# A change to a kernel

A Trainium2 kernel in Tile. Each change is traced through the code before it is run; then its result is given, and at the end why.

## The inputs

From the reference program:

~~~python
D_MODEL = 1024
BATCH = 1
SEQ = 2048
DEPTH = 1
HEAD_DIM = 64
N_SLOTS = 8
GROUP_PATTERNS = ((128, 1), (512, 4), (2048, 16))
N_ATTN_GROUPS = len(GROUP_PATTERNS)
ATTN_WIDTH = N_SLOTS * HEAD_DIM
QKV_WIDTH = N_ATTN_GROUPS * ATTN_WIDTH
BLOCK = 128
SSM_WIDTH = 512
SSM_GROUP = 16
SSM_GROUPS = SSM_WIDTH // SSM_GROUP
SSM_STATE = 64
DT_MIN = 1e-3
DT_MAX = 1e-1
N_BRANCHES = 2
D_IN = 3 * QKV_WIDTH + ATTN_WIDTH + 2 * SSM_WIDTH + N_BRANCHES * D_MODEL
DEEPNORM_ALPHA = (2.0 * DEPTH) ** 0.25
DEEPNORM_BETA = (8.0 * DEPTH) ** -0.25
LN_EPS = 1e-5
kernel_name = "hybrid_dilated_attn_s5_gated_deepnorm"
_drawn_inputs = setup_inputs
def setup_inputs(seed: int = 0) -> dict:
    key = jax.random.key(seed)
    ks = jax.random.split(key, 20)
    f32 = jnp.float32
    def nrm(k, shape, scale):
        return jax.random.normal(k, shape, f32) * scale
    x = jax.random.normal(ks[0], (BATCH, SEQ, D_MODEL), f32)
    w_in = nrm(ks[1], (DEPTH, D_MODEL, D_IN), D_MODEL ** -0.5)
    w_in = w_in.at[:, :, 2 * QKV_WIDTH:3 * QKV_WIDTH].multiply(DEEPNORM_BETA)
    lam_re = -0.5 + nrm(ks[2], (DEPTH, SSM_GROUPS, SSM_STATE), 0.01)
    lam_im = (math.pi * jnp.arange(SSM_STATE, dtype=f32))[None, None, :] + nrm(ks[3], (DEPTH, SSM_GROUPS, SSM_STATE), 0.01)
    log_dt = jax.random.uniform(ks[4], (DEPTH, SSM_GROUPS), f32, math.log(DT_MIN), math.log(DT_MAX))
    b_re = nrm(ks[5], (DEPTH, SSM_GROUPS, SSM_STATE, SSM_GROUP), (2.0 * SSM_GROUP) ** -0.5)
    b_im = nrm(ks[6], (DEPTH, SSM_GROUPS, SSM_STATE, SSM_GROUP), (2.0 * SSM_GROUP) ** -0.5)
    c_re = nrm(ks[7], (DEPTH, SSM_GROUPS, SSM_GROUP, SSM_STATE), (2.0 * SSM_STATE) ** -0.5)
    c_im = nrm(ks[8], (DEPTH, SSM_GROUPS, SSM_GROUP, SSM_STATE), (2.0 * SSM_STATE) ** -0.5)
    d_skip = nrm(ks[9], (DEPTH, SSM_WIDTH), 1.0)
    w_glu = nrm(ks[10], (DEPTH, SSM_WIDTH, SSM_WIDTH), SSM_WIDTH ** -0.5)
    b_glu = nrm(ks[11], (DEPTH, SSM_WIDTH), 0.01)
    w_attn_up = nrm(ks[12], (DEPTH, ATTN_WIDTH, D_MODEL), ATTN_WIDTH ** -0.5)
    w_ssm_up = nrm(ks[13], (DEPTH, SSM_WIDTH, D_MODEL), SSM_WIDTH ** -0.5)
    w_o = nrm(ks[14], (DEPTH, D_MODEL, D_MODEL), DEEPNORM_BETA * D_MODEL ** -0.5)
    ln_g = 1.0 + nrm(ks[15], (DEPTH, D_MODEL), 0.01)
    ln_b = nrm(ks[16], (DEPTH, D_MODEL), 0.01)
    return {"x": x, "w_in": w_in, "lam_re": lam_re, "lam_im": lam_im, "log_dt": log_dt,
            "b_re": b_re, "b_im": b_im, "c_re": c_re, "c_im": c_im, "d_skip": d_skip,
            "w_glu": w_glu, "b_glu": b_glu, "w_attn_up": w_attn_up, "w_ssm_up": w_ssm_up,
            "w_o": w_o, "ln_g": ln_g, "ln_b": ln_b}
def setup_inputs(seed=0):
    import zlib
    import numpy as np
    out = dict(_drawn_inputs(seed))
    spreads = {}
    factors = {'lam_re': 64.0,
     'lam_im': 64.0,
     'log_dt': 64.0,
     'b_re': 64.0,
     'b_im': 64.0,
     'c_re': 64.0,
     'c_im': 64.0,
     'w_glu': 3.421,
     'b_glu': 200.0,
     'ln_g': 187.772,
     'ln_b': 187.404}
    for name, (base, spread) in spreads.items():
        noise = np.random.default_rng([zlib.crc32(name.encode()), seed]).standard_normal(out[name].shape)
        drawn = base * np.exp(spread * noise) if base else spread * noise
        out[name] = __import__('jax').numpy.asarray(drawn.astype(out[name].dtype))
    for name, factor in factors.items():
        out[name] = (out[name] * factor).astype(out[name].dtype)
    return out
~~~

## The kernel

This version passes the check below. Parts that the changes do not touch are left out, as marked.

~~~python
import math
from contextlib import ExitStack
import numpy as np
import concourse.bass as bass
import concourse.tile as tile
from concourse import mybir
from concourse._compat import with_exitstack
F32 = mybir.dt.float32
F32R = mybir.dt.float32r
I32 = mybir.dt.int32
AF = mybir.ActivationFunctionType
OP = mybir.AluOpType
PSUM = bass.MemoryType.PSUM
DRAM = bass.MemoryType.DRAM
SEQ, DM = 2048, 1024
HALF = 1024
NPAIR = 4
DIL = (1, 4, 16)
ALPHA = 2.0 ** 0.25
LN_EPS = 1e-5
FAR = 3.0e34
S5_TOTAL = 320.0
GC = 4
def f32_parts(value, bits, count):
    parts, rest = [], value
    for _ in range(count - 1):
        m, e = math.frexp(rest)
        p = math.ldexp(round(math.ldexp(m, bits)), e - bits)
        parts.append(p)
        rest -= p
    parts.append(rest)
    return parts
@with_exitstack
def layer_kernel(ctx, tc, xT, xnat, w_in, w_up, w_glu, w_o, bglu, lng, lnb,
                 lam_re, lam_im, log_dt, b_re, b_im, c_re, c_im, dskip, ident_c, tabs_c, out):
    nc = tc.nc
    V, A, P, T, S = nc.vector, nc.scalar, nc.gpsimd, nc.tensor, nc.sync
    consts = ctx.enter_context(tc.tile_pool(name="consts", bufs=1))
    xpool = ctx.enter_context(tc.tile_pool(name="xpool", bufs=1))
    dram = ctx.enter_context(tc.tile_pool(name="dram", bufs=1, space=DRAM))
    psum = ctx.enter_context(tc.tile_pool(name="psum", bufs=1, space=PSUM))
    wp = ctx.enter_context(tc.tile_pool(name="wp", bufs=1))
    ctx.enter_context(tc.manual_schedule())
    ident = consts.tile([128, 128], F32, name="ident")
    S.dma_start(ident, ident_c)
    tabs = consts.tile([128, 2, 256], F32, name="tabs")
    S.dma_start(tabs, tabs_c)
    bgl = consts.tile([128, 4], F32, name="bgl")
    S.dma_start(bgl, bglu)
    def ps_tile(tag, bufs=1):
        return psum.tile([128, 512], F32, name=tag, tag=tag, bufs=bufs)
    uD = dram.tile([512, 16, 128], F32, name="uD")
    yD = dram.tile([512, 16, 128], F32, name="yD")
    attnD = [[dram.tile([128, HALF], F32, name=f"attnD{h}{p}") for p in range(NPAIR)] for h in range(2)]
    zsD = [[dram.tile([128, HALF], F32, name=f"zsD{h}{p}") for p in range(4)] for h in range(2)]
    gD = [[dram.tile([128, HALF], F32, name=f"gD{h}{d}") for d in range(16)] for h in range(2)]
    tabD = dram.tile([128, 1472], F32, name="tabD")
    statD = [[dram.tile([3, 2, 2, HALF], F32, name=f"statD{h}{p}") for p in range(NPAIR)] for h in range(2)]
    coefD = [[dram.tile([3, 2, HALF], F32, name=f"coefD{h}{p}") for p in range(NPAIR)] for h in range(2)]
    ncar = (1, 4, 8)
    carD = [[dram.tile([ncar[g], 128, 4, 128], F32, name=f"carD{p}{g}") for g in range(3)]
            for p in range(NPAIR)]
    X = {}
    def x_tiles(kt):
        X["h", kt] = xpool.tile([128, HALF], F32R, name=f"xh{kt}", tag=f"x{kt}")
        X["l", kt] = xpool.tile([128, HALF], F32R, name=f"xl{kt}", tag=f"x{8 + kt}")
        return X["h", kt], X["l", kt]
    def split_x(kt, raw):
        hi, lo = x_tiles(kt)
        A.copy(hi, raw)
        V.tensor_tensor(lo, raw, hi.bitcast(F32), op=OP.subtract)
    def first_x(pool):
        for kt in range(8):
            raw = pool.tile([128, HALF], F32, name="og", bufs=4)
            S.dma_start(raw, xT[0, kt])
            split_x(kt, raw)
            yield 1.0
    def next_x(h, last, raws):
        for kt, w in enumerate(last):
            yield w
            if kt:
                split_x(kt - 1, raws[kt - 1])
        split_x(7, raws[7])
    class Weights:
        def __init__(self, plan):
            self.plan, self.raws, self.splits, self.i = plan, [], [], 0
            self.open = False
        def fetch(self, upto):
            while len(self.raws) < min(upto, len(self.plan)):
                src = self.plan[len(self.raws)]
                n = src.shape[1]
                raw = wp.tile([128, HALF], F32, name="wraw", tag="wraw", bufs=2)
                A.dma_start(raw[:, :n], src)
                self.raws.append((raw, n))
        def split(self, upto):
            upto = min(upto, len(self.plan))
            self.fetch(upto)
            while len(self.splits) < upto:
                self.begin()
                self.finish()
        def begin(self):
            raw, n = self.raws[len(self.splits)]
            hi = wp.tile([128, HALF], F32R, name="whi", tag="whi", bufs=2)
            lo = wp.tile([128, HALF], F32R, name="wlo", tag="wlo", bufs=2)
            self.splits.append((hi, lo))
            self.part(0)
        def part(self, k):
            hi, lo = self.splits[-1]
            raw, n = self.raws[len(self.splits) - 1]
            c = slice(k * n // 2, (k + 1) * n // 2)
            A.copy(hi[:, c], raw[:, c])
            P.tensor_tensor(lo[:, c], raw[:, c], hi[:, c].bitcast(F32), op=OP.subtract)
            self.open = k == 0
        def finish(self):
            if self.open:
                self.part(1)
        def take(self):
            self.split(self.i + 1)
            self.finish()
            self.i += 1
            return self.splits[self.i - 1]
        def ahead(self):
            if len(self.splits) <= self.i < len(self.plan):
                self.fetch(self.i + 1)
                self.begin()
        def ahead2(self):
            self.finish()
            self.fetch(self.i + 2)
    def gemm(wts, nkt, mh, ml, evac, outer=False, w=None, k0=0):
        hi, lo = w or wts.take()
        last = 3 * nkt - 1
        lead = k0 == 0
        def mms(ps, t, kt):
            cols = slice(t * 512, (t + 1) * 512)
            wc = slice((k0 + kt) * 128, (k0 + kt + 1) * 128)
            for n, (w, m) in enumerate(((hi, mh), (hi, ml), (lo, mh))):
                T.matmul(ps, w[:, wc], m(kt)[:, cols], start=kt == 0 and n == 0, stop=3 * kt + n == last)
        if outer:
            ps = [ps_tile("proj", 2) for _ in range(2)]
# ... lines 140 to 150 left out
        for t in range(2):
            ps = ps_tile("proj", 2)
# ... lines 153 to 162 left out
            yield 6 * 0.216
    def xgemm(wts, evac, outer=False):
        return gemm(wts, 8, lambda k: X["h", k], lambda k: X["l", k], evac, outer)
    def interleave(bulk, bulk_total, side, side_total):
        b = s = 0.0
        import os
        bulk_on = side_on = True
        while bulk_on or side_on:
            if side_on and (not bulk_on or s / side_total <= b / bulk_total):
                try:
                    s += next(side)
                except StopIteration:
                    side_on = False
            else:
                try:
                    b += next(bulk)
                except StopIteration:
                    bulk_on = False
        print("ILV", b, bulk_total, s, side_total)
    def iter_until(gen, total):
        s = 0.0
        while s < total:
            w = next(gen)
            s += w
            yield w
    def with_load(load, use):
        wts.fetch(wts.i + 1)
        next(load)
        wts.split(wts.i + 1)
        next(load, None)
        for w in use:
            next(load, None)
            yield w
    def chain(gens):
        for g in gens:
            yield from g
    def gdst(ap, g, t):
        if g == 0:
            return ap.rearrange("c (n p) -> c p n", p=16)[:, 8 * t:8 * t + 8, :]
        if g == 1:
            return ap.rearrange("c (a n j) -> c j a n", a=4, j=4)[:, 2 * t:2 * t + 2]
        return ap[:, 512 * t:512 * t + 512]
    def gsrc(ap, g):
        if g == 0:
            return ap.rearrange("c (p n) -> c p n", p=8)
        if g == 1:
            return ap.rearrange("c (j a n) -> c j a n", j=2, a=4)
        return ap
    def gview(ap, g):
        if g == 0:
            return ap.rearrange("c (n p) -> c p n", p=16)
        if g == 1:
            return ap.rearrange("c (a n j) -> c j a n", a=4, j=4)
        return ap
    def pview(ap, g):
        if g == 0:
            return ap.rearrange("c (p n) -> c p n", p=16)
        if g == 1:
            return ap.rearrange("c (j a n) -> c j a n", j=4, a=4)
        return ap
    class Job:
        pass
    def job_proj(ap, wts, h, pair, g):
        j = Job()
        j.h, j.pair, j.g = h, pair, g
        j.QA = ap.tile([128, HALF], F32R, name="QA", bufs=2)
        j.QB = ap.tile([128, HALF], F32R, name="QB", bufs=2)
        j.QL = ap.tile([128, HALF], F32R, name="QL", bufs=2)
        j.KA = ap.tile([128, HALF], F32R, name="KA", bufs=2)
        j.KB = ap.tile([128, HALF], F32R, name="KB", bufs=2)
        j.VT = ap.tile([128, HALF], F32, name="VT", bufs=1)
        def ev_q(t, ps):
            a, b = ps[0:64], ps[64:128]
            A.copy(gdst(j.QA[0:64], g, t), gsrc(a, g))
            A.copy(gdst(j.QB[64:128], g, t), gsrc(b, g))
            V.tensor_tensor(gdst(j.QL[0:64], g, t), gsrc(a, g),
                            gdst(j.QA[0:64].bitcast(F32), g, t), op=OP.subtract)
            V.tensor_tensor(gdst(j.QL[64:128], g, t), gsrc(b, g),
                            gdst(j.QB[64:128].bitcast(F32), g, t), op=OP.subtract)
            if t == 1:
                S.dma_start(j.QA[64:128].bitcast(F32), j.QA[0:64].bitcast(F32))
                S.dma_start(j.QB[0:64].bitcast(F32), j.QB[64:128].bitcast(F32))
        def ev_k(t, ps):
            a, b = ps[0:64], ps[64:128]
            A.copy(gdst(j.KA[0:64], g, t), gsrc(a, g))
            A.copy(gdst(j.KB[64:128], g, t), gsrc(b, g))
            V.tensor_tensor(gdst(j.KA[64:128], g, t), gsrc(a, g),
                            gdst(j.KA[0:64].bitcast(F32), g, t), op=OP.subtract)
            V.tensor_tensor(gdst(j.KB[0:64], g, t), gsrc(b, g),
                            gdst(j.KB[64:128].bitcast(F32), g, t), op=OP.subtract)
        def ev_v(t, ps):
            A.copy(gdst(j.VT, g, t), gsrc(ps, g))
# ... lines 255 to 261 left out
    def fin(ap, h, pair):
        yield
        yield
        cst = ap.tile([128, 6, 16], F32, name="cst")
        S.dma_start(cst, bass.AP(tensor=statD[h][pair].tensor, offset=statD[h][pair].offset,
                                 ap=[[16, 128], [2 * HALF, 6], [1, 16]]))
        yield
        nm = cst.rearrange("q (g s) c -> q g s c", g=3)
        M = ap.tile([128, 16], F32, name="cM")
        e = ap.tile([128, 3, 16], F32, name="ce")
        d = ap.tile([128, 3, 16], F32, name="cd")
# ... lines 273 to 281 left out
        S.dma_start(bass.AP(tensor=coefD[h][pair].tensor, offset=coefD[h][pair].offset,
                            ap=[[16, 128], [2 * HALF, 3], [1, 16]]), e)
# ... lines 284 to 287 left out
        def load_coef(g):
            if last:
                cB[g] = ap.tile([128, HALF], F32, name="cB" + "012"[g], tag=("QA", "QB", "QL")[g], bufs=2)
            else:
                cB[g] = ap.tile([128, HALF], F32, name="cB")
            for s in range(2):
                S.dma_start(cB[g][64 * s:64 * s + 64],
                            bass.AP(tensor=coefD[h][pair].tensor,
                                    offset=coefD[h][pair].offset + (2 * g + s) * HALF,
                                    ap=[[0, 64], [1, HALF]]))
# ... lines 298 to 313 left out
        V.scalar_tensor_tensor(o[2], o[2], 4.0, zsil[pair], op0=OP.mult, op1=OP.mult)
# ... lines 315 to 318 left out
    def step_fin():
        for f in list(fins):
            if next(f, self_done) is self_done:
                fins.remove(f)
    def job_attn(ap, j):
        h, pair, g = j.h, j.pair, j.g
        r = DIL[g]
        bias = ap.tile([128, 2, 256], F32, name="bias")
# ... lines 327 to 329 left out
        VA = ap.tile([128, 8, 128], F32R, name="VA", tag="VA", bufs=2)
        VB = ap.tile([128, 8, 128], F32R, name="VB", tag="VB", bufs=2)
        def v_side(q):
            vt = ps_tile("tr", 2)
            for i in range(4):
                T.transpose(vt[:, i * 128:(i + 1) * 128], j.VT[:, (4 * q + i) * 128:(4 * q + i + 1) * 128], ident)
            v4 = vt.rearrange("k (i c) -> k i c", i=4)
            sl = slice(4 * q, 4 * q + 4)
            A.copy(VA[:, sl, 0:64], v4[:, :, 0:64])
            A.copy(VB[:, sl, 64:128], v4[:, :, 64:128])
            V.tensor_tensor(VA[:, sl, 64:128], v4[:, :, 0:64], VA[:, sl, 0:64].bitcast(F32), op=OP.subtract)
            V.tensor_tensor(VB[:, sl, 0:64], v4[:, :, 64:128], VB[:, sl, 64:128].bitcast(F32), op=OP.subtract)
        def save_car():
            keep = {0: slice(7, 8), 1: slice(1, 8, 2), 2: slice(0, 8)}[g]
            cd = carD[pair][g].rearrange("t k f c -> k t f c")
            S.dma_start(cd[:, :, 0], j.KA.bitcast(F32).rearrange("k (t c) -> k t c", c=128)[:, keep])
            S.dma_start(cd[:, :, 1], j.KB.bitcast(F32).rearrange("k (t c) -> k t c", c=128)[:, keep])
            S.dma_start(cd[:, :, 2], VA[:, keep].bitcast(F32))
            S.dma_start(cd[:, :, 3], VB[:, keep].bitcast(F32))
# ... lines 349 to 361 left out
        def load_car(i, what):
            if 0 <= i < 8 and prev[i] == "car":
                n = "kv".index(what)
                car[what, i] = ap.tile([128, 2, 128], F32R, name="car" + what, bufs=2)
                S.dma_start(car[what, i].bitcast(F32), carD[pair][g][car_idx[i]][:, 2 * n:2 * n + 2])
        st = ap.tile([128, 2, 2, 8], F32, name="st", bufs=2)
        PT = {}
        for w in "hl":
            PT[w] = ap.tile([128, 2, 6, 128], F32R, name="PT" + w)
        Sx, O = {}, {}
        KK = (j.KA, j.KB)
        QQ = (j.QA, j.QB)
        VV = (VA, VB)
        og[pair, g] = ap.tile([128, HALF], F32, name="og", bufs=4)
        def scol(i):
            return (i if g != 1 else (i % 2) * 4 + i // 2)
        def scores(i):
# ... lines 379 to 382 left out
                def mm(c0, n, k):
                    T.matmul(ps2[s][:, c0:c0 + n], QQ[s][:, qc], k, start=True, stop=False)
                    T.matmul(ps2[s][:, c0:c0 + n], j.QL[rows, qc], k[rows], start=False, stop=True)
# ... lines 386 to 392 left out
            sx = ap.tile([128, 2, 256], F32, name="Sx", bufs=2)
# ... lines 394 to 419 left out
        def pv(i):
# ... lines 421 to 442 left out
            if i % 4 == 3:
                ot = ap.tile([128, 512], F32, name="ot")
# ... lines 445 to 470 left out
        sr = ap.tile([32, 128], F32, name="sr")
# ... lines 472 to 497 left out
    def u_block(h, b, outer=False):
        def ev(t, ps):
            ut = wp.tile([128, 512], F32, name="th", tag="th", bufs=2)
            A.copy(ut, ps)
            S.dma_start(uD[b * 128:(b + 1) * 128, 8 * t:8 * t + 8, 64 * h:64 * h + 64],
                        ut.rearrange("c (p n) -> c p n", p=8))
        return xgemm(wts, ev, outer)
    def za_block(ap, pair):
        def ev(t, ps):
            if t == 0:
                zsil[pair] = ap.tile([128, HALF], F32, name="zs", bufs=1)
            zt = wp.tile([128, 512], F32, name="th", tag="th", bufs=2)
            A.activation(zt, ps, AF.Tanh, scale=0.5)
            V.scalar_tensor_tensor(zsil[pair][:, t * 512:(t + 1) * 512], zt, 1.0, ps, op0=OP.add, op1=OP.mult)
        return xgemm(wts, ev)
    def zs_block(h, b, outer=False):
        def ev(t, ps):
            zt = wp.tile([128, 512], F32, name="th", tag="th", bufs=2)
            A.activation(zt, ps, AF.Tanh, scale=0.5)
            V.scalar_tensor_tensor(zt, zt, 1.0, ps, op0=OP.add, op1=OP.mult)
            S.dma_start(zsD[h][b][:, t * 512:(t + 1) * 512], zt)
        return xgemm(wts, ev, outer)
    def gate_block(h, d, outer=False, early=False):
        box = {}
        def ev(t, ps):
            cols = slice(t * 512, (t + 1) * 512)
            if early:
                zt = wp.tile([128, 512], F32, name="th", tag="th", bufs=2)
                A.activation(zt, ps, AF.Tanh, scale=0.5)
                S.dma_start(gD[h][d][:, cols], zt)
                return
            if t == 0:
                box["g"] = gp.tile([128, HALF], F32, name="gt", tag=f"g{d % 4}")
            A.activation(box["g"][:, cols], ps, AF.Tanh, scale=0.5)
            if t == 1:
                S.dma_start(gD[h][d], box["g"])
# ... lines 534 to 548 left out
    wts = Weights(plan)
    def drain(g):
        for _ in g:
            pass
    BLK = 48 * 0.216
    G = 32
    def s5_tables(sp):
# ... lines 556 to 558 left out
        arena = [sp.tile([128, HALF], F32, name=n, tag=n, bufs=2) for n in ("VA", "VB") for _ in range(2)]
        used = [0] * 4
        def cut(n):
            i = min(k for k in range(4) if used[k] + n <= HALF)
            used[i] += n
            return arena[i][:, used[i] - n:used[i]]
        def cut3(k):
            return cut(G * k).rearrange("s (g k) -> s g k", g=G)
        def small():
            return cut(G)
        tmp = {}
        def tm(k):
            if k not in tmp:
                tmp[k] = small()
            return tmp[k]
# ... lines 574 to 578 left out
        def mul(o, a, b):
            V.tensor_tensor(o, a, b, op=OP.mult)
        def add(o, a, b):
            V.tensor_tensor(o, a, b, op=OP.add)
        def sub(o, a, b):
            V.tensor_tensor(o, a, b, op=OP.subtract)
        def ts(o, a, s1, op0, s2=None, op1=None):
            if s2 is None:
                V.tensor_scalar(o, a, s1, None, op0=op0)
            else:
                V.tensor_scalar(o, a, s1, s2, op0=op0, op1=op1)
        def rnd(o, a):
            ts(o, a, 12582912.0, OP.add)
            ts(o, o, 12582912.0, OP.subtract)
        def poly(o, r, cs):
            ts(o, r, cs[0], OP.mult, cs[1], OP.add)
            for c in cs[2:]:
                mul(o, o, r)
                ts(o, o, c, OP.add)
        ib = small().bitcast(I32)
        def pow2(o, k):
            ts(o, k, 127.0, OP.add, 8388608.0, OP.mult)
            V.tensor_copy(ib, o)
            V.tensor_copy(o, ib.bitcast(F32))
# ... lines 603 to 685 left out
        def cmul(dr, di, a_r, a_i, b_r, b_i, tt):
            mul(dr, a_r, b_r)
            mul(tt, a_i, b_i)
            sub(dr, dr, tt)
            mul(di, a_r, b_i)
            mul(tt, a_i, b_r)
            add(di, di, tt)
# ... lines 693 to 716 left out
        tk = cut(16)
# ... lines 718 to 727 left out
    def s5_views(sp):
        tab = sp.tile([128, 1472], F32, name="tab")
        s5_views.tab = tab
        q = lambda a, b: tab[:, a:b].rearrange("s (g k) -> s g k", g=G)
        return (q(0, 256), q(256, 512), q(512, 800), q(800, 1088),
                tab[:, 1088:1472].rearrange("s (g n w) -> s g n w", g=16, n=8))
    with tc.tile_pool(name="ap", bufs=1) as ap:
# ... lines 735 to 737 left out
        for h in range(2):
# ... lines 739 to 753 left out
            if h == 0:
                raws = []
                for kt, tag in enumerate(("QA", "QB", "QL", "KA", "KB", "VA", "VB", "og")):
                    raws.append(ap.tile([128, HALF], F32, name=f"xr{kt}", tag=tag, bufs=4 if tag == "og" else 2))
# ... lines 758 to 760 left out
                interleave(chain(zs[:3] + [next_x(1, zs[3], raws)]), 4 * BLK, part, 5.0)
        def tail():
            yield from pend
            while fins:
                step_fin()
                yield 1.0
        gates1 = [gate_block(1, d, d == 15, d < 2) for d in range(16)]
        interleave(chain([zs_block(1, b) for b in range(4)] + gates1[:2]), 6 * BLK, tail(), 34.0)
    gp = ctx.enter_context(tc.tile_pool(name="gp", bufs=1))
    def s5(sp):
        prm = {"dk": sp.tile([128, G], F32, name="p_dk")}
# ... lines 772 to 774 left out
        K0D = dram.tile([16, G, 240], F32, name="K0D")
        zt = sp.tile([16, 112], F32, name="zt0")
# ... lines 777 to 779 left out
        for nm in ("r0", "i0", "r1", "i1"):
            zb[nm] = sp.tile([128, 192], F32, name="zb" + nm)
            V.memset(zb[nm][:, 0:64], 0.0)
        def setup(c):
            g0 = c * GC
            gs = slice(g0, g0 + GC)
            E = sp.tile([128, GC, 8, 16], F32, name="E")
            E2 = sp.tile([128, GC, 9, 16], F32, name="E2", tag="E2")
            F = sp.tile([128, GC, 9, 16], F32, name="F", bufs=2)
            for nm, src in (("br", b_re), ("bi", b_im), ("cr", c_re), ("ci", c_im)):
                prm[nm] = sp.tile([128, GC, 16], F32, name="p_" + nm, bufs=2)
# ... lines 791 to 803 left out
            MI = sp.tile([128, GC, 128], F32, name="MI", bufs=2)
            MD = sp.tile([128, GC, 128], F32, name="MD", bufs=2)
            for q in range(GC // 4):
# ... lines 807 to 811 left out
                k0 = sp.tile([16, 4, 128], F32, name="k0")
# ... lines 813 to 830 left out
        def load_u(pg):
            if pg >= 16:
                return
            uT[pg] = sp.tile([128, 2, 2, 128], F32, name="uT", bufs=4)
            for i in range(2):
                ch = (2 * pg + i) * 16
                for hh in range(2):
                    S.dma_start(uT[pg][:, i, hh],
                                uD[ch:ch + 16, 8 * hh:8 * hh + 8].rearrange("c j n -> j c n"))
        mats = {}
        def setup_all():
            for c in range(G // GC):
                while c >= front[0] + 2:
                    yield None
                mats[c] = yield from setup(c)
        front = [0]
        st_gen = setup_all()
        def ensure(c):
            while c < G // GC and c not in mats:
                w = next(st_gen, None)
                yield w or 0.0
        def feed():
            w = next(st_gen, None)
            return w or 0.0
        BRI, XSt = {}, {}
        def part_a(pg):
            F, MI, MD = mats[2 * pg // GC]
            U = uT[pg]
# ... lines 859 to 862 left out
            BR = sp.tile([128, 2, 128], F32, name="BR", bufs=2)
            BI = sp.tile([128, 2, 128], F32, name="BI", bufs=2)
# ... lines 865 to 870 left out
        def part_b(pg):
            BR, BI = BRI[pg]
            sc = lambda n, w: ks[:, pg, n, w:w + 1]
            D = slice(64, 192)
            def stt(o, a, s, b):
                V.scalar_tensor_tensor(o, a, s, b, op0=OP.mult, op1=OP.add)
# ... lines 877 to 896 left out
            XS = sp.tile([128, 2, 2, 128], F32, name="XS", bufs=2)
# ... lines 898 to 910 left out
        def part_c(pg):
            F, MI, MD = mats[2 * pg // GC]
            U, XS = uT[pg], XSt[pg]
            Y = sp.tile([128, 2, 2, 128], F32, name="Y", bufs=1)
# ... lines 915 to 927 left out
        NP_ = G // 2
# ... lines 929 to 934 left out
        for pg in range(NP_ + 1):
            load_u(pg + 2)
            if pg < NP_:
# ... lines 938 to 943 left out
                for k, w in enumerate(b):
                    yield w
                    yield feed()
                    if k == 3 and pg:
                        part_c(pg - 1)
                        yield 1.7
            else:
                part_c(pg - 1)
                yield 1.7
    Y_ = {}
    def yprep(h, pool, tag, w, ring):
        c = math.sqrt(0.044715)
        def one(b):
            y = pool.tile([128, HALF], F32, name="ys", tag=f"{tag}{12 + b % ring}")
            S.dma_start(y, yD[b * 128:(b + 1) * 128, :, 64 * h:64 * h + 64])
            yield
            yield
            yield
            yf = pool.tile([128, HALF], F32, name=f"yf{b}", tag=f"{tag}{8 + b}")
            A.activation(yf, y, AF.Square, scale=c)
            yield
            V.scalar_tensor_tensor(yf, yf, 1.0, y, op0=OP.add, op1=OP.mult)
            yield
            A.activation(yf, yf, AF.Tanh, scale=math.sqrt(2.0 / math.pi))
            yield
            V.scalar_tensor_tensor(yf, yf, 1.0, y, op0=OP.add, op1=OP.mult)
            yield
            hi = pool.tile([128, HALF], F32R, name=f"yh{b}", tag=f"{tag}{b}")
            lo = pool.tile([128, HALF], F32R, name=f"yl{b}", tag=f"{tag}{4 + b}")
            A.activation(hi, yf, AF.Copy, scale=0.5)
            yield
            V.scalar_tensor_tensor(lo, yf, 0.5, hi.bitcast(F32), op0=OP.mult, op1=OP.subtract)
            Y_[h, b] = (hi, lo, yf)
        gens = [one(b) for b in range(4)]
        lag = 2 if ring == 4 else 4
        for k in range(10 + 3 * lag):
            for b in range(4):
                if k >= lag * b:
                    next(gens[b], None)
            yield w
    def stage_glu(h, sact, stile, zs):
        for e in range(4):
            box = {}
            def ev(t, ps):
                if t == 0:
                    box["hi"], box["lo"] = stile(e)
                cols = slice(t * 512, (t + 1) * 512)
                th = wp.tile([128, 512], F32, name="th", tag="th", bufs=2)
                A.activation(th, ps, AF.Tanh, scale=0.5, bias=bgl_h[:, e:e + 1])
                V.scalar_tensor_tensor(th, th, 1.0, Y_[h, e][2][:, cols], op0=OP.add, op1=OP.mult)
                V.tensor_tensor(th, th, zs[e][:, cols].bitcast(F32), op=OP.mult)
                A.copy(box["hi"][:, cols], th)
                V.tensor_tensor(box["lo"][:, cols], th, box["hi"][:, cols].bitcast(F32), op=OP.subtract)
                if t == 1:
                    sact.append((box["hi"], box["lo"]))
            if e % 2 == 0:
                w = wts.take()
            yield from gemm(wts, 4, lambda k: Y_[h, k][0], lambda k: Y_[h, k][1], ev, w=w, k0=4 * (e % 2))
    def load_act(h, act, atag, raws):
        for p in range(NPAIR):
            hi, lo = atag(2 * p, "ah"), atag(2 * p + 1, "al")
            A.copy(hi, raws[p])
            V.tensor_tensor(lo, raws[p], hi.bitcast(F32), op=OP.subtract)
            act.append((hi, lo))
            yield
    def stage_y(h, act, sact, mact, mtag, gtag, ring):
        lds = {}
        def load(d):
            if d < 8:
                lds[d] = gtag(2 * (d % ring)), gtag(2 * (d % ring) + 1)
                for i in range(2):
                    S.dma_start(lds[d][i], gD[h][8 * i + d])
        for d in range(ring):
            load(d)
        yield 0.0
        for d in range(8):
            w = wts.take()
            g = lds[d]
            m = mtag(2 * d, "mh"), mtag(2 * d + 1, "ml")
            for i, src in enumerate((act, sact)):
                for t in range(2):
                    cols = slice(t * 512, (t + 1) * 512)
                    ps = ps_tile("proj", 2)
                    for kt in range(4):
                        wc = slice((4 * i + kt) * 128, (4 * i + kt + 1) * 128)
                        for n, (a, b) in enumerate(((0, 0), (0, 1), (1, 0))):
                            T.matmul(ps, w[a][:, wc], src[kt][b][:, cols],
                                     start=kt == 0 and n == 0, stop=kt == 3 and n == 2)
                        if kt == 1:
                            yield 6 * 0.216
                            if (i, t) == (0, 0):
                                wts.ahead()
                            if (i, t) == (0, 1):
                                wts.ahead2()
                    V.scalar_tensor_tensor(g[i][:, cols], g[i][:, cols], 1.0, ps, op0=OP.add, op1=OP.mult)
                    if i:
                        V.tensor_tensor(g[1][:, cols], g[1][:, cols], g[0][:, cols], op=OP.add)
                        A.copy(m[0][:, cols], g[1][:, cols])
                        P.tensor_tensor(m[1][:, cols], g[1][:, cols], m[0][:, cols].bitcast(F32), op=OP.subtract)
                    yield 6 * 0.216
            mact.append(m)
            load(d + ring)
    bgl_h = consts.tile([128, 4], F32, name="bgl_h")
    V.tensor_scalar(bgl_h, bgl, 0.5, None, op0=OP.mult)
    def token_rows(ap_, h, tt):
        return ap_.rearrange("(n p) d -> p n d", p=16)[2 * tt:2 * tt + 2, 64 * h:64 * h + 64]
    LN = {}
    def load_ln():
        for i, (nm, src) in enumerate((("g", lng), ("b", lnb))):
            LN[nm] = gp.tile([128, DM], F32, name="ln" + nm, tag=f"a{i}")
            S.dma_start(LN[nm], bass.AP(tensor=src.tensor, offset=src.offset, ap=[[0, 128], [1, DM]]))
    HTAG = (("a2", "a3", "a4", "a5", "g0", "g1", "g2", "g3"),
            ("g0", "g1", "g2", "g3", "a2", "a3", "a4", "a5"))
    Hs, BS = {}, {}
    lnq = []
    def tick():
        while lnq:
            if next(lnq[0], self_done) is not self_done:
                return
            lnq.pop(0)
    def load_h(h, tts):
        for tt in tts:
            Hs[tt] = gp.tile([128, DM], F32, name=f"h{tt}", tag=HTAG[h][tt])
            BS[tt] = gp.tile([128, 4, 6], F32, name="bs", tag="bs", bufs=8)
            rows = token_rows(xnat, h, tt)
            for pp in range(2):
                S.dma_start(Hs[tt][64 * pp:64 * pp + 64], rows[pp])
    def stage_c(h, mact, final):
        banks = (("proj", 2), ("proj", 2), ("tr", 2), ("tr", 2), ("sca", 1), ("scb", 1), ("oa", 1), ("ob", 1))
        ps = {}
        for q in range(4):
            cols = slice(q * 256, (q + 1) * 256)
            pc = slice(q % 2 * 256, q % 2 * 256 + 256)
            def mms(tt, half_k, w):
                if half_k == 0 and q % 2 == 0:
                    ps[tt] = ps_tile(*banks[tt])
                tok = slice(tt * 128, (tt + 1) * 128)
                for k4 in range(4):
                    kt = 4 * half_k + k4
                    wc = slice(k4 * 256, (k4 + 1) * 256)
                    for n, (m, wx) in enumerate(((0, 0), (1, 0), (0, 1))):
                        T.matmul(ps[tt][:, pc], mact[kt][m][:, tok], w[wx][:, wc],
                                 start=kt == 0 and n == 0, stop=kt == 7 and n == 2)
            def done(tt):
                x = Hs[tt]
                V.scalar_tensor_tensor(x[:, cols], x[:, cols], 16.0 * ALPHA, ps[tt][:, pc],
                                       op0=OP.mult, op1=OP.add)
                V.bn_stats(BS[tt][:, q], x[:, cols])
                if q == 3:
                    g = layer_norm(h, tt, x, BS[tt], final)
                    if final:
                        drain(g)
                    else:
                        lnq.append(g)
            if q == 3 and final:
                ws = [wts.take(), wts.take()]
                for tt in range(8):
                    for half_k in range(2):
                        mms(tt, half_k, ws[half_k])
                        yield 1.3
                    done(tt)
                return
            for half_k in range(2):
                w = wts.take()
                for tt in range(8):
                    mms(tt, half_k, w)
                    if half_k == 1:
                        done(tt)
                    if tt == 0:
                        wts.ahead()
                    if tt == 2:
                        wts.ahead2()
                    tick()
                    yield 1.3
    def layer_norm(h, tt, x, bs, tail):
        mv = wp.tile([128, 2], F32, name="mv", tag="mv", bufs=2)
        v = wp.tile([128, 4], F32, name="rv", tag="rv", bufs=2)
        ri = wp.tile([128, 1], I32, name="ri", tag="ri", bufs=2)
        V.bn_aggr(mv, bs)
        V.tensor_scalar(v[:, 0:1], mv[:, 1:2], 256.0 * LN_EPS, None, op0=OP.add)
        if tail:
            A.activation(v[:, 1:2], v[:, 0:1], AF.Sqrt)
            V.scalar_tensor_tensor(x, x, mv[:, 0:1], LN["g"], op0=OP.subtract, op1=OP.mult)
            y = ri.bitcast(F32)
            V.reciprocal(y, v[:, 1:2])
        else:
            V.tensor_copy(v[:, 1:2], v[:, 0:1].bitcast(I32))
            V.tensor_scalar(v[:, 1:2], v[:, 1:2], -0.5, 1597463007.0, op0=OP.mult, op1=OP.add)
            V.tensor_copy(ri, v[:, 1:2])
        y, t = ri.bitcast(F32), v[:, 2:3]
        for _ in range(1 if tail else 3):
            V.scalar_tensor_tensor(t, y, v[:, 0:1], y, op0=OP.mult, op1=OP.mult)
            V.tensor_scalar(t, t, -0.5, 1.5, op0=OP.mult, op1=OP.add)
            V.tensor_tensor(v[:, 3:4], y, t, op=OP.mult)
            y = v[:, 3:4]
        rows = token_rows(out, h, tt)
        if not tail:
            yield
            V.scalar_tensor_tensor(x, x, mv[:, 0:1], LN["g"], op0=OP.subtract, op1=OP.mult)
            yield
            V.scalar_tensor_tensor(x, x, y, LN["b"], op0=OP.mult, op1=OP.add)
            for pp in range(2):
                S.dma_start(rows[pp], x[64 * pp:64 * pp + 64])
        else:
            for k in range(2):
                c = slice(512 * k, 512 * k + 512)
                A.activation(x[:, c], x[:, c], AF.Copy, scale=y)
                (V if k else P).tensor_tensor(x[:, c], x[:, c], LN["b"][:, c], op=OP.add)
                for pp in range(2):
                    S.dma_start(rows[pp][:, c], x[64 * pp:64 * pp + 64, c])
        yield
    mpbox = {}
    def s5_side():
        with tc.tile_pool(name="sp", bufs=1) as sp:
            yield from s5(sp)
        mpbox["mp"] = ctx.enter_context(tc.tile_pool(name="mp", bufs=1))
        yield from yprep(1, mpbox["mp"], "m", 1.6, 4)
    def tags(pool, base, off, dt=F32R):
        return lambda k, nm="ld": pool.tile([128, HALF], dt, name=f"{nm}{k}", tag=f"{base}{off + k}")
    def beside(bulk, side, every=1):
        for k, w in enumerate(bulk):
            yield w
            if k % every == 0:
                next(side, None)
        for _ in side:
            pass
    act, sact, mact = {0: [], 1: []}, {0: [], 1: []}, {0: [], 1: []}
    xr, zs, ar = [], {0: [], 1: []}, {0: [], 1: []}
    gates0 = [gate_block(0, d, d == 0) for d in range(16)]
    def load_x0():
        for kt in range(8):
            xr.append(gp.tile([128, HALF], F32, name=f"xr{kt}", tag=f"a{kt}"))
            S.dma_start(xr[kt], xT[0, kt])
        yield 0.0
    def load_zs(h, tiles):
        for e in range(4):
            zs[h].append(tiles(e))
            S.dma_start(zs[h][e].bitcast(F32), zsD[h][e])
    def load_ar(h, tiles, ps):
        for p in ps:
            ar[h].append(tiles(p))
            S.dma_start(ar[h][p], attnD[h][p])
    def early1():
        load_zs(1, lambda e: gp.tile([128, HALF], F32R, name=f"sl{e}", tag=f"a{2 * e + 1}"))
        load_ar(1, lambda p: gp.tile([128, HALF], F32, name=f"ar{p}", tag=f"a{2 * p}"), range(4))
        yield 0.0
    interleave(chain(gates1[2:8] + [load_x0()] + gates1[8:15] + [next_x(0, gates1[15], xr)]
                     + gates0[:8] + [early1()] + gates0[8:]),
               30.0 * BLK, s5_side(), S5_TOTAL)
    mp = mpbox["mp"]
    la = load_act(1, act[1], tags(xpool, "x", 0), ar[1])
    next(la)
    drain(beside(stage_glu(1, sact[1], lambda e: (gp.tile([128, HALF], F32R, name=f"sh{e}", tag=f"a{2 * e}"),
                                                  zs[1][e]), zs[1]), la))
    sy = stage_y(1, act[1], sact[1], mact[1], tags(mp, "m", 0), tags(xpool, "x", 8, F32), 4)
    next(sy)
    load_h(1, range(4))
    drain(sy)
    load_h(1, range(4, 8))
    load_ln()
    load_ar(0, lambda p: gp.tile([128, HALF], F32, name=f"ar{p}", tag=f"a{6 + p}"), range(2))
    drain(beside(stage_c(1, mact[1], False), yprep(0, xpool, "x", 1.0, 2), 2))
    load_zs(0, lambda e: xpool.tile([128, HALF], F32R, name=f"zl{e}", tag=f"x{(14, 15, 12, 13)[e]}"))
    la = load_act(0, act[0], tags(mp, "m", 8), ar[0])
    next(la)
    load_ar(0, lambda p: gp.tile([128, HALF], F32, name=f"ar{p}", tag=f"a{4 + p}"), range(2, 4))
    for _ in beside(stage_glu(0, sact[0], lambda e: tuple(mp.tile([128, HALF], F32R, name=f"s{n}{e}", tag=f"m{2 * e + n}")
                                                           for n in range(2)), zs[0]), la, 4):
        tick()
    for _ in stage_y(0, act[0], sact[0], mact[0], tags(xpool, "x", 0),
                     lambda k: gp.tile([128, HALF], F32, name="ld", tag=("a6", "a7", "g0", "g1", "g2", "g3")[k]), 3):
        tick()
    while lnq:
        tick()
    load_h(0, range(8))
    drain(stage_c(0, mact[0], True))
_OUTS = [((SEQ, DM), 'float32')]
def host_layout(inp):
# ... lines 1222 to 1227 left out
    def blocks(w, nf):
        kk, ff = w.shape
        return c(w.reshape(kk // 128, 128, ff // nf, nf).transpose(2, 1, 0, 3).reshape(ff // nf, 128, -1))
# ... lines 1231 to 1237 left out
    for nm in ("lam_re", "lam_im"):
        t = a[nm][0].T
        d[nm] = c(np.concatenate([t, t], 0))
    d["log_dt"] = c(np.broadcast_to(a["log_dt"][0][None, :], (128, 32)))
    for nm in ("b_re", "b_im"):
        t = a[nm][0].transpose(1, 0, 2)
# ... lines 1244 to 1247 left out
    d["dskip"] = c(np.tile(a["d_skip"][0].reshape(32, 16).T, (8, 1)))
# ... lines 1249 to 1258 left out
def kernel(**inputs):
# ... lines 1260 to 1263 left out
    for name, a in host_layout(inputs).items():
        arrays[f"in_{name}_dram"] = a
        args[name] = nc.dram_tensor(f"in_{name}_dram", a.shape, mybir.dt.from_np(a.dtype), kind="ExternalInput").ap()
    args["out"] = nc.dram_tensor("out_0_dram", (SEQ, DM), F32, kind="ExternalOutput").ap()
# ... lines 1268 to 1272 left out
~~~

## The check

Each version is built for the chip and then run in the instruction-level simulator with its race detector on. The run must end, and the outputs must be finite and agree with the reference within bounds. A version can fail by a data race, a semaphore race, a deadlock, NaN or inf, wrong values, a read of memory that it has not written, or a refusal by the build. The simulator fills memory that was never written with NaN and refuses most reads of bytes that still belong to an earlier tile. Tile gives a tile its slot at its first write; tiles of one tag take their slots in the order in which the code first writes them, while other ready work may be reordered; a deadlock over slots is found when the kernel is built.

## Change 1, to the kernel above

~~~diff
--- before.py
+++ after.py
@@ -981,7 +981,7 @@
                 if k >= lag * b:
                     next(gens[b], None)
             yield w
-    def stage_glu(h, sact, stile, zs):
+    def stage_glu(h, sact, stile, zs, L=V):
         for e in range(4):
             box = {}
             def ev(t, ps):
@@ -993,7 +993,7 @@
                 V.scalar_tensor_tensor(th, th, 1.0, Y_[h, e][2][:, cols], op0=OP.add, op1=OP.mult)
                 V.tensor_tensor(th, th, zs[e][:, cols].bitcast(F32), op=OP.mult)
                 A.copy(box["hi"][:, cols], th)
-                V.tensor_tensor(box["lo"][:, cols], th, box["hi"][:, cols].bitcast(F32), op=OP.subtract)
+                L.tensor_tensor(box["lo"][:, cols], th, box["hi"][:, cols].bitcast(F32), op=OP.subtract)
                 if t == 1:
                     sact.append((box["hi"], box["lo"]))
             if e % 2 == 0:
@@ -1089,12 +1089,11 @@
                 V.scalar_tensor_tensor(x[:, cols], x[:, cols], 16.0 * ALPHA, ps[tt][:, pc],
                                        op0=OP.mult, op1=OP.add)
                 V.bn_stats(BS[tt][:, q], x[:, cols])
-                if q == 3:
-                    g = layer_norm(h, tt, x, BS[tt], final)
-                    if final:
-                        drain(g)
-                    else:
-                        lnq.append(g)
+                if q == 3 and final:
+                    if tt in (1, 3, 5):
+                        norm_tail(h, (tt - 1, tt))
+                    elif tt > 5:
+                        norm_tail(h, (tt,))
             if q == 3 and final:
                 ws = [wts.take(), wts.take()]
                 for tt in range(8):
@@ -1113,51 +1112,73 @@
                         wts.ahead()
                     if tt == 2:
                         wts.ahead2()
-                    tick()
                     yield 1.3
-    def layer_norm(h, tt, x, bs, tail):
-        mv = wp.tile([128, 2], F32, name="mv", tag="mv", bufs=2)
-        v = wp.tile([128, 4], F32, name="rv", tag="rv", bufs=2)
-        ri = wp.tile([128, 1], I32, name="ri", tag="ri", bufs=2)
-        V.bn_aggr(mv, bs)
-        V.tensor_scalar(v[:, 0:1], mv[:, 1:2], 256.0 * LN_EPS, None, op0=OP.add)
-        if tail:
-            A.activation(v[:, 1:2], v[:, 0:1], AF.Sqrt)
-            V.scalar_tensor_tensor(x, x, mv[:, 0:1], LN["g"], op0=OP.subtract, op1=OP.mult)
-            y = ri.bitcast(F32)
-            V.reciprocal(y, v[:, 1:2])
-        else:
-            V.tensor_copy(v[:, 1:2], v[:, 0:1].bitcast(I32))
-            V.tensor_scalar(v[:, 1:2], v[:, 1:2], -0.5, 1597463007.0, op0=OP.mult, op1=OP.add)
-            V.tensor_copy(ri, v[:, 1:2])
-        y, t = ri.bitcast(F32), v[:, 2:3]
-        for _ in range(1 if tail else 3):
-            V.scalar_tensor_tensor(t, y, v[:, 0:1], y, op0=OP.mult, op1=OP.mult)
+        lnq.append(norm_queue(h, range(8)))
+    def norm_stats(tts):
+        n = len(tts)
+        mv = wp.tile([128, 8, 2], F32, name="mv", tag="mv", bufs=2)
+        v = wp.tile([128, 4, 8], F32, name="rv", tag="rv", bufs=2)
+        for i, tt in enumerate(tts):
+            V.bn_aggr(mv[:, i], BS[tt])
+        V.tensor_scalar(v[:, 0, :n], mv[:, :n, 1], 256.0 * LN_EPS, None, op0=OP.add)
+        return mv, v
+    def newton(y, v, n, steps):
+        ve, t, o = v[:, 0, :n], v[:, 2, :n], v[:, 3, :n]
+        for _ in range(steps):
+            V.tensor_tensor(t, y, y, op=OP.mult)
+            V.tensor_tensor(t, t, ve, op=OP.mult)
             V.tensor_scalar(t, t, -0.5, 1.5, op0=OP.mult, op1=OP.add)
-            V.tensor_tensor(v[:, 3:4], y, t, op=OP.mult)
-            y = v[:, 3:4]
-        rows = token_rows(out, h, tt)
-        if not tail:
-            yield
-            V.scalar_tensor_tensor(x, x, mv[:, 0:1], LN["g"], op0=OP.subtract, op1=OP.mult)
-            yield
-            V.scalar_tensor_tensor(x, x, y, LN["b"], op0=OP.mult, op1=OP.add)
+            V.tensor_tensor(o, y, t, op=OP.mult)
+            y = o
+        return o
+    def norm_queue(h, tts):
+        n = len(tts)
+        mv, v = norm_stats(tts)
+        ri = wp.tile([128, 8], I32, name="ri", tag="ri", bufs=1)
+        V.tensor_copy(v[:, 1, :n], v[:, 0, :n].bitcast(I32))
+        V.tensor_scalar(v[:, 1, :n], v[:, 1, :n], -0.5, 1597463007.0, op0=OP.mult, op1=OP.add)
+        V.tensor_copy(ri[:, :n], v[:, 1, :n])
+        y = newton(ri[:, :n].bitcast(F32), v, n, 3)
+        for i, tt in enumerate(tts):
+            x = Hs[tt]
+            yield
+            V.scalar_tensor_tensor(x, x, mv[:, i, 0:1], LN["g"], op0=OP.subtract, op1=OP.mult)
+            yield
+            V.scalar_tensor_tensor(x, x, y[:, i:i + 1], LN["b"], op0=OP.mult, op1=OP.add)
+            rows = token_rows(out, h, tt)
             for pp in range(2):
                 S.dma_start(rows[pp], x[64 * pp:64 * pp + 64])
-        else:
-            for k in range(2):
-                c = slice(512 * k, 512 * k + 512)
-                A.activation(x[:, c], x[:, c], AF.Copy, scale=y)
-                (V if k else P).tensor_tensor(x[:, c], x[:, c], LN["b"][:, c], op=OP.add)
-                for pp in range(2):
-                    S.dma_start(rows[pp][:, c], x[64 * pp:64 * pp + 64, c])
         yield
+    def norm_tail(h, tts):
+        n = len(tts)
+        mv, v = norm_stats(tts)
+        A.activation(v[:, 1, :n], v[:, 0, :n], AF.Sqrt)
+        for i, tt in enumerate(tts):
+            x = Hs[tt]
+            V.scalar_tensor_tensor(x, x, mv[:, i, 0:1], LN["g"], op0=OP.subtract, op1=OP.mult)
+        V.reciprocal(v[:, 1, :n], v[:, 1, :n])
+        y = newton(v[:, 1, :n], v, n, 1)
+        for i, tt in enumerate(tts):
+            x = Hs[tt]
+            k = 1024 if n == 2 else 384
+            a, b = slice(0, k), slice(k, 1024)
+            A.activation(x[:, a], x[:, a], AF.Copy, scale=y[:, i:i + 1])
+            P.tensor_tensor(x[:, a], x[:, a], LN["b"][:, a], op=OP.add)
+            if k < 1024:
+                V.scalar_tensor_tensor(x[:, b], x[:, b], y[:, i:i + 1], LN["b"][:, b], op0=OP.mult, op1=OP.add)
+            rows = token_rows(out, h, tt)
+            for pp in range(2):
+                (A if n == 1 and pp else S).dma_start(rows[pp], x[64 * pp:64 * pp + 64])
     mpbox = {}
     def s5_side():
         with tc.tile_pool(name="sp", bufs=1) as sp:
             yield from s5(sp)
         mpbox["mp"] = ctx.enter_context(tc.tile_pool(name="mp", bufs=1))
         yield from yprep(1, mpbox["mp"], "m", 1.6, 4)
+    tk = [0]
+    def tock(n):
+        tk[0] += 1
+        return tk[0] % n == 0
     def tags(pool, base, off, dt=F32R):
         return lambda k, nm="ld": pool.tile([128, HALF], dt, name=f"{nm}{k}", tag=f"{base}{off + k}")
     def beside(bulk, side, every=1):
@@ -1175,8 +1196,8 @@
             xr.append(gp.tile([128, HALF], F32, name=f"xr{kt}", tag=f"a{kt}"))
             S.dma_start(xr[kt], xT[0, kt])
         yield 0.0
-    def load_zs(h, tiles):
-        for e in range(4):
+    def load_zs(h, tiles, es):
+        for e in es:
             zs[h].append(tiles(e))
             S.dma_start(zs[h][e].bitcast(F32), zsD[h][e])
     def load_ar(h, tiles, ps):
@@ -1184,7 +1205,7 @@
             ar[h].append(tiles(p))
             S.dma_start(ar[h][p], attnD[h][p])
     def early1():
-        load_zs(1, lambda e: gp.tile([128, HALF], F32R, name=f"sl{e}", tag=f"a{2 * e + 1}"))
+        load_zs(1, lambda e: gp.tile([128, HALF], F32R, name=f"sl{e}", tag=f"a{2 * e + 1}"), range(4))
         load_ar(1, lambda p: gp.tile([128, HALF], F32, name=f"ar{p}", tag=f"a{2 * p}"), range(4))
         yield 0.0
     interleave(chain(gates1[2:8] + [load_x0()] + gates1[8:15] + [next_x(0, gates1[15], xr)]
@@ -1202,14 +1223,20 @@
     load_h(1, range(4, 8))
     load_ln()
     load_ar(0, lambda p: gp.tile([128, HALF], F32, name=f"ar{p}", tag=f"a{6 + p}"), range(2))
-    drain(beside(stage_c(1, mact[1], False), yprep(0, xpool, "x", 1.0, 2), 2))
-    load_zs(0, lambda e: xpool.tile([128, HALF], F32R, name=f"zl{e}", tag=f"x{(14, 15, 12, 13)[e]}"))
+    zt0 = lambda e: xpool.tile([128, HALF], F32R, name=f"zl{e}", tag=f"x{(14, 15, 12, 13)[e]}")
+    sc = beside(stage_c(1, mact[1], False), yprep(0, xpool, "x", 1.0, 2), 2)
+    for k, _ in enumerate(sc):
+        if k == 20:
+            load_zs(0, zt0, range(2))
+        if k == 56:
+            load_zs(0, zt0, range(2, 4))
     la = load_act(0, act[0], tags(mp, "m", 8), ar[0])
     next(la)
     load_ar(0, lambda p: gp.tile([128, HALF], F32, name=f"ar{p}", tag=f"a{4 + p}"), range(2, 4))
     for _ in beside(stage_glu(0, sact[0], lambda e: tuple(mp.tile([128, HALF], F32R, name=f"s{n}{e}", tag=f"m{2 * e + n}")
-                                                           for n in range(2)), zs[0]), la, 4):
-        tick()
+                                                           for n in range(2)), zs[0], P), la, 4):
+        if tock(4):
+            tick()
     for _ in stage_y(0, act[0], sact[0], mact[0], tags(xpool, "x", 0),
                      lambda k: gp.tile([128, HALF], F32, name="ld", tag=("a6", "a7", "g0", "g1", "g2", "g3")[k]), 3):
         tick()
~~~

### Trace

1. The hunks, in order.
 - `stage_glu` gains `L=V`; the `lo` subtraction goes to `L` (tiles `th`, `box["hi"]`, `box["lo"]`).
 - `stage_c.done` no longer queues a norm per tile; in the final pass it calls `norm_tail` on pairs (0,1), (2,3), (4,5), then 6 and 7.
 - The `tick()` inside `stage_c` goes away. After the `q` loop, `lnq.append(norm_queue(h, range(8)))` queues one generator.
 - `layer_norm` becomes `norm_stats`, `newton`, `norm_queue` and `norm_tail`; tags `mv` [128,8,2], `rv` [128,4,8], `ri` [128,8].
 - `tock(n)` is new: true on every nth call.
 - `load_zs` takes a list of tiles; for half 0 it now runs at k = 20 and k = 56 of `stage_c(1)`, tags x14, x15, x12, x13.
 - The `stage_glu(0)` loop passes `P` and ticks only on `tock(4)`.

2. Is the `lo` subtraction legal on `P`? Its operands are `th` from `wp`, and `box["hi"]` and `box["lo"]` from `mp`, all SBUF. The PSUM tile `ps` is read only by the activation `A.activation(th, ps, ...)`. The Trainium skill's PSUM page bars GpSimd from PSUM; no operand here is there. `P.tensor_tensor(m[1][:, cols], ...)` has the same operand kinds. Legal.

3. Do the early `load_zs` calls meet a live tile? `yprep(0, xpool, "x", 1.0, 2)` has `lag` 4 and 22 trips. `beside` resumes it after each even k, so trip j runs after k = 2j. Its generator b writes `ys` in trip 4b and reads it last in its seventh step, trip 4b+6.
 - k = 20: tags x14 and x15 were last `stage_y(1)` loads for d = 7, drained earlier; `yprep` with ring 2 uses x12 and x13 for `ys`. Free.
 - k = 56: `stage_c(1)` yields 4·2·8 = 64 times, so k = 56 is reached. `ys` of b = 2 (x12) is last read in trip 14, after k = 28; b = 3 (x13) in trip 18, after k = 36. All 22 trips are over after k = 42. Their reads are already written in the code, so the slots can come free. Closed by `if k == 56`.

4. The new norms, by value. `bn_aggr(mv[:, i], BS[tt])` fills mean and variance; `v[:, 0, :n]` gets variance plus epsilon. `newton` forms y·y·ve, then 1.5 − 0.5 of that, then the product with y. In the second trip `y = o`, and `o = y*t` in place reads elementwise what it overwrites. `norm_tail` takes the root, then the reciprocal in place, then one step. Column `v[:, 1]` is written before it is read in both routes. The arithmetic is the old one, for several columns.

5. `norm_tail` splits: for n = 2, `k = 1024`, so A scales and P adds the whole row; for n = 1, A and P cover 0:384 and V covers 384:1024 with `LN["b"]`. The output DMA comes after both. `P` sees only SBUF. The added footprint of `mv`, `rv` and `ri` is a few hundred bytes per partition; the total cannot be formed because parts of the pools are left out.

6. When does `norm_queue(1)` finish its tiles? It is appended when `stage_c(1)` is exhausted, so no tick has run on it before `stage_glu(0)`. By hand:
 - tick 1: statistics and Newton, up to the first `yield` (tile 0).
 - tick 2: subtract and multiply for tile 0.
 - tick 3: the second multiply and the two `S.dma_start(rows[pp], ...)` for tile 0, then the yield for tile 1.
 - tick 2i+3 emits the last access of tile i. Tile 1 needs tick 5, tile 3 tick 9, tile 7 tick 17.

7. How many ticks come before `stage_y(0)`? Lines inside `gemm` are left out, but its visible yield has weight `6 * 0.216`, and `BLK = 48 * 0.216` is a block of eight contraction tiles with 48 matmuls. Each yield therefore covers two contraction tiles, and `nkt=4` gives 24 matmuls and 4 yields. Four values of `e` give 16 yields. `beside` passes those and no others. `tock(4)` is true at calls 4, 8, 12 and 16: four ticks. Even a yield per contraction tile would make 32 calls and 8 ticks, short of the 9 for tile 3. The old count closes exactly: 8 ticks in `stage_c` at q = 3, half 1, and 16 in `stage_glu`, makes 24, which is three per norm for 8 norms.

8. Does `stage_y(0)` need those tiles gone? `HTAG[1]` is `("g0", "g1", "g2", "g3", "a2", ...)`, so for h = 1 tiles 0 to 3 sit in g0 to g3. `stage_y(0)` has ring 3 and begins with `for d in range(ring): load(d)` before its first yield. The tags are `("a6", "a7", "g0", "g1", "g2", "g3")`: d = 0 takes a6, a7; d = 1 takes g0, g1; d = 2 takes g2, g3. Each load is an `S.dma_start(lds[d][i], gD[h][8 * i + d])` that first writes the new tile.
 After four ticks tile 0 (g0) has had its last access, and tile 1 (g1) has only its first multiply. Tiles 2 and 3 (g2, g3) have not been touched by the norm.

9. Can the load into g1 wait it out? The tags g0 to g3 have one slot each (`gp` has `bufs=1`). The new tile needs the slot of `Hs[1]`, which is released only when all its accessors are through. Those still to come are the V multiply that adds `LN["b"]`, and then `S.dma_start(rows[pp], x[...])`. They are written at tick 5, which is the `tick()` after the first `next` of `stage_y(0)`. So the store of `Hs[1]` follows the load into g1 on the same queue, `S`, and the kernel runs under `tc.manual_schedule()`, which keeps the written order. The load waits for a store that stands behind it. g2 and g3 have the same cycle with `Hs[2]` and `Hs[3]`.

10. Does a reordering escape it? The tiles of one tag get their slots in the order of the code, and `Hs[1]` holds g1 until its output is stored. Swapping the load behind the store would need the S stream reordered, which the manual schedule does not do. The later `while lnq: tick()` comes after `stage_y(0)` and cannot help. The a6 and a7 loads do not depend on the norms; `load_act` consumes `ar[0]`, its four steps reached at k = 0, 4, 8 (after the explicit `next(la)`).

11. Weighing. The engines and operands are legal, the values agree, and the early `zl` loads find free slots. The certain fault is the thinning of ticks: 4 where tile 3 needs 9, while `stage_y(0)` claims g1, g2 and g3 at once. It does not depend on timing and arises over slots, so the build should find it. No read of stale bytes comes first, since the new write has to wait for the slot. The forecast is a deadlock on the slots of g1 to g3.

Verdict before the run: it deadlocks (chance of passing: 5 in 100).

### Result

The version deadlocked.

~~~text
DeadlockException: Deadlock detected!
Tile ld_18736 (needed by I-18738, InstDMACopy from kernel.py::1015) is waiting for a slot of tag 'g1' of pool 'gp' (bufs=1); all of that tag's slots are held by h1_16911.
Tile proj_18924 (needed by I-18925, InstMatmult from kernel.py::1030) is waiting for a slot of tag 'proj' (without tag= or offset=, a tile's tag is its name) of pool 'psum' (bufs=2); all of that tag's slots are held by proj_18884, proj_18901.
If the tiles on a line above must be live at the same time, raise bufs= for their tag or give some of them another tag.
  line 1295, in kernel: with tile.TileContext(nc) as tc:
~~~

## Why change 1 failed

Another version passed the same check. Against the failing version:

~~~diff
--- before.py
+++ after.py
@@ -1006,14 +1006,14 @@
             V.tensor_tensor(lo, raws[p], hi.bitcast(F32), op=OP.subtract)
             act.append((hi, lo))
             yield
-    def stage_y(h, act, sact, mact, mtag, gtag, ring):
+    def stage_y(h, act, sact, mact, mtag, gtag, ring, first):
         lds = {}
         def load(d):
             if d < 8:
                 lds[d] = gtag(2 * (d % ring)), gtag(2 * (d % ring) + 1)
                 for i in range(2):
                     S.dma_start(lds[d][i], gD[h][8 * i + d])
-        for d in range(ring):
+        for d in range(first):
             load(d)
         yield 0.0
         for d in range(8):
@@ -1041,6 +1041,8 @@
                         A.copy(m[0][:, cols], g[1][:, cols])
                         P.tensor_tensor(m[1][:, cols], g[1][:, cols], m[0][:, cols].bitcast(F32), op=OP.subtract)
                     yield 6 * 0.216
+                if d == 0 and first + i < ring:
+                    load(first + i)
             mact.append(m)
             load(d + ring)
     bgl_h = consts.tile([128, 4], F32, name="bgl_h")
@@ -1216,7 +1218,7 @@
     next(la)
     drain(beside(stage_glu(1, sact[1], lambda e: (gp.tile([128, HALF], F32R, name=f"sh{e}", tag=f"a{2 * e}"),
                                                   zs[1][e]), zs[1]), la))
-    sy = stage_y(1, act[1], sact[1], mact[1], tags(mp, "m", 0), tags(xpool, "x", 8, F32), 4)
+    sy = stage_y(1, act[1], sact[1], mact[1], tags(mp, "m", 0), tags(xpool, "x", 8, F32), 4, 4)
     next(sy)
     load_h(1, range(4))
     drain(sy)
@@ -1238,7 +1240,7 @@
         if tock(4):
             tick()
     for _ in stage_y(0, act[0], sact[0], mact[0], tags(xpool, "x", 0),
-                     lambda k: gp.tile([128, HALF], F32, name="ld", tag=("a6", "a7", "g0", "g1", "g2", "g3")[k]), 3):
+                     lambda k: gp.tile([128, HALF], F32, name="ld", tag=("a6", "a7", "g0", "g1", "g2", "g3")[k]), 3, 1):
         tick()
     while lnq:
         tick()
~~~

Tag g1 of pool `gp` has one slot, and the message says that `h1_16911` holds it while `ld_18736` waits. The code supplies the order. `norm_queue` finishes tile i at tick 2i+3, so `Hs[1]` gets its second multiply and its store at tick 5. The change removes `tick()` from `stage_c` and thins the `stage_glu` loop to `if tock(4)`, which by its likely 16 yields gives 4 ticks. `stage_y(0)` then runs `for d in range(ring): load(d)` before its first yield, so the `S.dma_start(lds[d][i], gD[h][8 * i + d])` into g1 stands ahead of the `Hs[1]` store on `S`. Under `tc.manual_schedule()` that store never comes.

The proj line is likely a consequence: block d = 1 cannot be evacuated into g1.

The failing version's parent had 8 + 16 = 24 ticks, three for each of 8 norms, so every tile was stored first. The repair loads only d = 0 (a6, a7) at the start. By the same count `load(1)` follows 4 + 1 + 4 = 9 ticks and `load(2)` 13, while tile 1 needs 5 and tiles 2 and 3 need 7 and 9. This cures the order; it does not merely silence the check.

On a chip. The build stops while the instructions are being ordered, so no program exists and nothing reaches a chip.

The trace in hindsight. Steps 8 and 9 decided it: the load into g1 is written before tick 5, so it stands ahead of the `Hs[1]` store on `S`. Recounted: 2i+3 gives 3, 5, 7 and 9 for tiles 0 to 3; four ticks leave tile 1 after its first multiply; the old 8 + 16 = 24 closes; the `yprep` trips 14 and 18 fall at k = 28 and 36. Step 7 rested on the partly left-out `gemm`; its bound of 8 ticks, below the 9 for tile 3, does not by itself cover g1, but the message names g1 and supports the count of four. The early `zl` loads, the `P` subtraction and `norm_tail` stand unchanged in the passing version, so their doubts close there.

To carry over. When a change thins or moves the ticks that drain a queue of deferred work, count the ticks reached before each later load that takes a one-slot tag still held by that work, and check that the last access of the old tile is written before the load on its queue.
